# A change to a kernel

A Trainium2 kernel in raw Bass. Each change is traced through the code before it is run; then its result is given, and at the end why.

## The inputs

From the reference program:

~~~python
D_MODEL = 1024
BATCH = 1
SEQ = 256
DEPTH = 2
GRID_W = 64
CTX_LEN = 256
HEAD_DIM = 64
NA_HEADS = 8
NA_WIN_H = 8
NA_WIN_W = 16
GQA_Q_HEADS = 8
GQA_KV_HEADS = 2
GQA_REP = GQA_Q_HEADS // GQA_KV_HEADS
NA_WIDTH = NA_HEADS * HEAD_DIM
GQA_Q_WIDTH = GQA_Q_HEADS * HEAD_DIM
GQA_KV_WIDTH = GQA_KV_HEADS * HEAD_DIM
IN_SIZES = (NA_WIDTH, NA_WIDTH, NA_WIDTH, GQA_Q_WIDTH, GQA_KV_WIDTH, GQA_KV_WIDTH, D_MODEL, D_MODEL)
IN_COLS = sum(IN_SIZES)
IN_SPLITS = tuple(int(v) for v in np.cumsum(IN_SIZES)[:-1])
D_FF = -(-(8 * D_MODEL) // (3 * 256)) * 256
Q_BLOCK = 128
ROPE_THETA = 10000.0
EPS = 1e-6
SCALE = HEAD_DIM ** -0.5
CHUNK = 64
N_HEADS_FOX = 6
N_HEADS_SB = 5
N_HEADS_DSA = 5
W_FOX = N_HEADS_FOX * HEAD_DIM
W_SB = N_HEADS_SB * HEAD_DIM
W_DSA = N_HEADS_DSA * HEAD_DIM
KV_LATENT = 128
N_IDX_HEADS = 4
IDX_DIM = 64
TOPK_MAX = 256
ROPE_THETA_2 = 500000.0
ROPE_DIM = HEAD_DIM // 4
D_FF_2 = 2816
N_BRANCH = 3
_drawn_inputs = setup_inputs
def setup_inputs(seed=0):
    out = dict(first_inputs(seed))
    for name, value in second_inputs(seed + 1).items():
        if name != "x":
            out[name + "_2"] = value
    return out
def setup_inputs(seed=0):
    import zlib
    import numpy as np
    out = dict(_drawn_inputs(seed))
    spreads = {}
    factors = {'norm1': 4.241,
     'na_rpb': 4.119,
     'q_gain': 8.0,
     'k_gain': 7.967,
     'g_ffn1_2': 3.015,
     'g_kv_latent_2': 7.344,
     'g_idx_k_2': 4.015,
     'g_ffn2_2': 4.574,
     'g_final_2': 2.772}
    for name, (base, spread) in spreads.items():
        noise = np.random.default_rng([zlib.crc32(name.encode()), seed]).standard_normal(out[name].shape)
        drawn = base * np.exp(spread * noise) if base else spread * noise
        out[name] = __import__('jax').numpy.asarray(drawn.astype(out[name].dtype))
    for name, factor in factors.items():
        out[name] = (out[name] * factor).astype(out[name].dtype)
    return out
~~~

## The kernel

This version passes the check below. Parts that the changes do not touch are left out, as marked.

~~~python
import itertools
from contextlib import ExitStack
import concourse.bass as bass
import numpy as np
from concourse import mybir
F32 = mybir.dt.float32
F32R = mybir.dt.float32r
ALU = mybir.AluOpType
ACT = mybir.ActivationFunctionType
AX_X = mybir.AxisListType.X
P = 128
S = 256
# ... lines 13 to 15 left out
DEPTH = 2
GRID_W = 64
WIN_W = 16
# ... lines 19 to 28 left out
SLOT = 2048
# ... lines 30 to 32 left out
T_BANKS = (5, 6)
# ... lines 34 to 47 left out
for _block, _names in (
        (0, (("ident", P), ("sum_heads", 6 * 16), ("sum_kv", 2 * 16), ("row_sel", 8), ("vec_sel", 64), ("spread", 6 * P))),
# ... lines 50 to 58 left out
def constants():
# ... lines 60 to 72 left out
    put("spread", p[:, None] == np.arange(6 * P)[None] // DH)
# ... lines 74 to 96 left out
    q = (np.arange(2)[None, :, None] * P + p[:, None, None])
    k = t[None, None, :]
    start = np.clip(q % GRID_W - WIN_W // 2, 0, GRID_W - WIN_W)
    inside = (k % GRID_W >= start) & (k % GRID_W < start + WIN_W)
    put("na_mask", np.where(inside, 0.0, NEG))
    put("causal", np.where(k <= q, 0.0, NEG))
    adm = k // 64 <= q // 64
    put("adm_cap", np.where(adm, BIG, NEG))
    put("strict", np.where(q < k, 0.0, NEG).reshape(P, 2 * S)[:, np.r_[0:S, S + P:2 * S]])
    put("tri", q <= k)
    put("later", p[:, None] >= p[None, :])
    return con
class Fill:
    def __init__(self, bank, room, full, taken):
        self.bank, self.room, self.full, self.taken = bank, room, full, taken
class Piece:
    def __init__(self, n, s, src, length):
        self.n, self.s, self.length = n, s, length
# ... lines 115 to 120 stand in the diff
        self.full, self.taken, self.lin, self.counts = [0] * 8, [0] * 8, 0, {}
        self.in_slot, self.held = [0] * RING, None
    def add(self, kind, **kw):
        self.items.append(dict(kind=kind, **kw))
        return self.items[-1]
    def fill(self, bank, takers=1):
        f = Fill(bank, self.taken[bank], self.full[bank] + 1, self.taken[bank] + takers)
        self.full[bank], self.taken[bank] = f.full, f.taken
        return f
    def linear(self):
        self.lin += 1
        if (self.lin - 1) % LIN == self.held:
            self.lin += 1
        return self.fill((self.lin - 1) % LIN)
    def piece(self, src, length, split=True):
        p = Piece(len(self.pieces), len(self.splits) if split else None, src, length)
        self.in_slot[p.slot] += 16 * len(p.srcs)
        p.landed = self.in_slot[p.slot]
        self.pieces.append(p)
# ... lines 140 to 142 left out
    def count(self, name, n=1):
        self.counts[name] = self.counts.get(name, 0) + n
        return self.counts[name]
    def look_ahead(self):
        done = 0
        for p in self.pieces:
# ... lines 149 to 154 left out
            p.ahead = done
def hybrid_kernel(nc, xt, vec_d, con_d, tables_d, rpb, w, out):
    with ExitStack() as ctx:
        def sb(name, n, kind=F32):
            return ctx.enter_context(nc.sbuf_tensor(name, [P, n], kind))
        def over(name, n, at, kind=F32R):
            return nc.alloc_sbuf_tensor_at(name, [P, n], kind, offset=at)
# ... lines 162 to 227 left out
        def normed(st, c):
            return y1[:, c * SQ:(c + 1) * SQ] if st["ahead"] else tmp[c % 4]
# ... lines 230 to 282 left out
        plan = Plan()
        add, fill, linear, piece, count = plan.add, plan.fill, plan.linear, plan.piece, plan.count
# ... lines 285 to 303 left out
        def mod_rows(l, units):
# ... lines 305 to 312 left out
            for j, vecs in units:
                f = fill(MOD_BANK)
                for c in range(KC):
                    behind()
                    half = c // 4
                    m = add("mod_acc", c=c, vecs=vecs, acc=count("mod_acc", 2 * vecs), before=summed_by.get(half if vecs == 1 else 1),
                            **loaded[len(own)])
                    own.append(m)
                    if c % 4 == 3:
                        total = dict(j=j, half=half, vecs=vecs, f=f, acc=m["acc"], sums=None if half else count("mod_sums"))
# ... lines 323 to 328 left out
        def mod_loads(l, js, bufs, after=None, src=mod_src):
            for i in range(KC * len(js)):
                k = len(loaded)
                loaded.append(dict(buf=bufs[k % 2], slot=k % 2, landed=16 * (k // 2 + 1)))
                yield add("mod_load", src=src(l, js[i // KC], i % KC), before=own[k - 2] if k > 1 else None,
                          after=after if i < 2 else None, **loaded[k])
        def some(unit, n):
            for _ in range(n):
                next(unit, None)
        def in_turn(unit, loads, n):
            for _ in range(n):
                next(unit, None)
                next(loads, None)
        def amps(l, which):
            add("amp", l=l, which=which, n=count("amp"))
        def sums(T, two=False):
            direct = dict(alone=turns_of[0] % 2, sq=plan.counts["squares"]) if last_alone[0] else {}
            return dict(T=T, two=two, added=plan.counts["sq_added"], f=fill(V_BANK), n=count("norm"), **direct)
        def spread(T, two=False):
            return dict(f2=fill(T_BANKS[0]), g=fill(T_BANKS[1]) if two else None)
        def half_norm(l, which, s, stride=SQ):
            n = dict(l=l, which=which, s=s, stride=stride, f2=fill(T_BANKS[s]), g=None, base=plan.counts["h"], y=plan.counts.get("norm_y", 0),
                     nf=plan.counts.get("norm_full", 0), odd=plan.counts.get("odd_lo", 0), **sums(S))
# ... lines 352 to 365 left out
        def by_stream(tiles, terms, g, src, l, which, among):
            def tile(p, c, m, s, **kw):
                return add("resid", pieces=[p], tiles=[(c, linear())], T=S, s=s, how="mod", parts=[[(0, at, k) for at, k in terms(m)]],
                           g=g, xd=[None], halves=None, nxt=[prep(c, S, "stats", s=s)], src=src, **kw)
            last = tiles[-1][0]
            for i, (p, c, m) in enumerate(tiles):
                tile(p, c, m, 0, quiet=i > 0, hold=p is last)
            x = half_norm(l, which, 0)
            add("half_row", n=x)
            for (p, c, m), (mids, first, behind) in zip(tiles, among):
                half_chunks(x, *first)
                tile(p, c, m, 1, quiet=True, mids={at: (what, x) for at, what in mids})
                for what in behind:
                    if isinstance(what, str):
                        add(what, p=last)
# ... lines 381 to 389 left out
        def full_norm(T, l, which, ahead=False):
            n = dict(sums(T), **spread(T))
            n = dict(l=l, which=which, base=plan.counts.get("h", 0), y=plan.counts.get("norm_y", 0),
                     nf=plan.counts.get("norm_full", 0), ahead=ahead, **n)
            if ahead:
                return add("norm_row", **n)
            apply_norm(n)
        def apply_norm(n):
            T = n["T"]
            add("apply" if n["ahead"] else "norm", **{k: x for k, x in n.items() if k != "kind"})
# ... lines 400 to 403 left out
        def prep(c, T, kind, g=None, s=None):
            wide = kind in ("final", "wide")
            kind = "defer" if kind == "wide" else kind
            k = 2 if kind == "final" else 1
            j = turns_of[0] = turns_of[0] + 1 if c or s else 0
            alone = last_alone[0] = c == KC - 1 and (kind == "defer" or kind == "stats" and (s is not None or T == S))
            d = dict(c=c, T=T, kind=kind, g=g, s=s, j=j, wide=wide, alone=alone, sq=count("squares", k), added=count("sq_added", 1 if c and not alone else 0))
            free_at[j % 2] = (free_at[j % 2][1], d["added"])
            d["free"] = free_at[j % 2][0] if j >= 3 else None
            if kind in ("defer", "final"):
                d["h"] = count("h")
            return d
        def feat(name, src, chunks, T, length=SLOT, fresh=None, norm=None, l=0):
            p = piece(src, length)
            together = fresh is not None and not norm
            both = [linear() for _ in chunks] if together else []
            for i, c in enumerate(chunks):
                f = both[i] if together else linear()
                feats[name, c] = f
                if norm:
                    norm.update((spread if i else sums)(**norm["of"]))
                add("feat", name=name, p=p, c=c, i=i, n=len(chunks), T=T, f=f, fresh=fresh if i == 0 else None, norm=norm, l=l,
                    tiles=[f] if not together else [] if i else both, stride=S if name[0] == "2" else SQ)
                yield c
        def run_all(*tiles):
            for t in tiles:
                for _ in t:
                    pass
        def tok(name, src, n, length, cols, T, dst, scaled=False, n_out=None):
# ... lines 433 to 435 left out
            add("tok", pieces=ps_, cols=cols, T=T, dst=dst, fs=fs, scaled=scaled, n=n_out or cols)
        def gate_up(src, i, T, fresh=None, norm=None, scaled=False, wide=False):
            p = piece(src, SLOT)
            a = linear()
            if norm:
                norm.update(sums(**norm["of"]))
            u = linear()
            if norm:
                norm.update(spread(**norm["of"]))
            add("gate_up", p=p, i=i, T=T, a=a, u=u, fresh=fresh, norm=norm, n=count("hid"), late=i > 0, scaled=count("gate_in") if scaled else None,
                wide=wide, silu=count("silu") if wide else None, halves=count("halves", 2) if wide else None, prev=last_u[0])
            last_u[0] = u
        last_prep = [None]
        def resid(srcs, tiles, T, how, parts, g=None, nxt=None):
            pieces, tiles = [piece(s, n) for s, n in srcs], [(c, linear()) for c in tiles]
            wide = how in ("half", "mod_wide")
            xd = [count("x_done") if wide else None for _ in tiles]
            halves = count("halves") if wide else None
            nxt = [prep(c, T, *nxt) if nxt else None for c, _ in tiles]
            add("resid", pieces=pieces, tiles=tiles, T=T, how=how, parts=parts, g=g, xd=xd, halves=halves, nxt=nxt,
                last=last_prep[0] if wide and tiles[0][0] else None)
            last_prep[0] = nxt[-1]
        def attention(pairs):
            steps = []
            for p in pairs:
                p["steps"] = []
                for t in range(2):
                    a = count("step") - 1
                    p["steps"].append(dict(p=p, t=t, a=a, nk=P if p["causal"] and t == 0 else p["nk"],
# ... lines 465 to 471 stand in the diff
                    return
                for c, args in g["split"]:
                    add("y_split", args=args, n=count("y"), after=c["V"], pad=c.get("pad"))
                g["split"] = []
                g["i"] += 1
                if i < len(steps):
                    steps[i]["S"] = [fill(S_BANKS[h]) for h in range(steps[i]["p"]["heads"])]
                if 3 <= i < len(steps) + 3 and steps[i - 3]["t"] == 1:
                    p = steps[i - 3]["p"]
                    p["V"] = fill(V_BANK)
                    if p["done"]:
                        g["split"].append((p, p["done"]))
# ... lines 484 to 490 stand in the diff
        def head_norm(chunks, sel, root, low=(0,) * 6):
            return dict(chunks=chunks, sel=sel, root=root, low=low, T=chunks[0][2], n=count("hnorm"), sq=[count("hsquares") for _ in chunks])
        def head_squares(hn, *which):
            for i in which:
                add("head_squares", hn=hn, i=i)
        def head_sums(hn):
            hn["f"] = fill(T_BANKS[0])
            add("head_sums", hn=hn)
        def head_spread(hn, *which):
            for i in which:
                hn["last"] = fill(T_BANKS[i % 2])
                add("head_spread", hn=hn, i=i, f=hn["last"])
        def first_tiles(f):
            n = dict(sq=count("squares", KC), f=fill(V_BANK), f2=fill(T_BANKS[0]), T=SQ, two=False, n=count("norm"), ahead=True)
            tiles = [(piece(f[i], SLOT), [linear(), linear() if i == 0 else fill(T_BANKS[1])]) for i in range(2)]
            order = [(i, half) for half in range(2) for i in range(2)]
            n.update(y=0, y_taken=n["f2"], h=0)
            count("h", KC)
            count("norm_y", KC - 1)
            count("sq_added", 0)
            banks = [[fill(b) for b in (MOD_BANK, TURN_BANK)] for _ in range(2)]
            turned = [fill(V_BANK) for _ in range(2)]
# ... lines 513 to 517 left out
            def turn(half):
                add("first_turn", half=half, of=banks[half], f=turned[half])
                n["amp", half] = count("amp")
            def split(j):
                i, half = order[j]
                add("first_split", p=tiles[i][0], half=half, j=j)
# ... lines 524 to 526 left out
            def parts(i, *chunks):
                for c in chunks:
                    add("first_part", p=tiles[i][0], fs=tiles[i][1], c=c, j=order.index((i, c // 4)), n=n)
# ... lines 530 to 534 left out
            turn(0)
# ... lines 536 to 547 left out
            turn(1)
# ... lines 549 to 552 left out
            return banks[1][1], tiles
        def first_tiles_out(tiles):
            for i, (p, fs) in enumerate(tiles):
                if i:
                    add("ahead", p=p)
# ... lines 558 to 560 left out
        def first_block(l):
            last = l == DEPTH - 1
            T = S if last else SQ
# ... lines 564 to 570 left out
            q = [feat("gq", f[4 + i], [2 * i, 2 * i + 1], T, fresh=fresh - KC if last and i == 0 else None) for i in range(2)]
            k = feat("gk", f[6].rearrange("p (k n) -> p k n", k=KC)[:, :, DH:DH + P], [0], SQ, length=KC * P, fresh=fresh if last else None)
            nq = [feat("naq", f[i], [2 * i, 2 * i + 1], T) for i in range(2)] if last else []
# ... lines 574 to 577 left out
            def na_pair(i, q0, k0, nk):
                return dict(q=naq[:, i * 512 + q0:i * 512 + q0 + S], k=nak[:, i * 512 + k0:i * 512 + k0 + nk], nk=nk, heads=2,
# ... lines 580 to 582 left out
            def gq_pair(i, q0, k0, nk):
                g = i // 2
                return dict(q=gq[:, i * 512 + q0:i * 512 + q0 + S], k=gk, key_at=lambda h: (0 if h == g else SQ) + k0, nk=nk, heads=2,
# ... lines 586 to 600 left out
            for u in range(8) if last else (0, 1, 4, 5, 2, 3):
                gate_tiles.append(feat("gate", f[7 + u], [2 * u, 2 * u + 1], T, l=l))
            def gate():
                for t in gate_tiles:
                    for c in t:
                        yield c
            gates = gate()
            if l == 0:
                first_tiles_out(first)
                run_all(*nk)
                add("tables", n=1, after=feats["nak", 0])
                add("na_bias", l=0, n=0, after=feats["nak", 0])
                vals = values()
                next(vals)
                tok("nav", w["w_nav"][l], 2, SLOT, 512, SQ, nav)
                next(vals)
                g = attention([na_pair(i, 0, 0, SQ) for i in range(4)] + [na_pair(i, S, S, S) for i in range(4)])
                for t in [k] + q:
# ... lines 619 to 684 stand in the diff
                    a["p"] = plan.items[-1]["p"]
                plan.items[-1].update(mids={18: ("sums", ny), 30: ("spread", ny)}, odd=nx["odd"])
                next(q[0])
                half_chunks(ny, 5, KC + 2)
                run_all(*q)
                for _ in k:
                    plan.items[-1]["odd"] = ny["odd"]
                add("na_bias", l=1, n=1, after=plan.items[-1]["f"])
                hn = head_norm(norm_chunks(), "sum_heads", hroot)
                head_squares(hn, 0, 1)
                run_all(nq[0])
                head_squares(hn, 2, 3)
                run_all(nq[1])
                head_squares(hn, 4)
                run_all(nk[0])
                head_sums(hn)
                run_all(nk[1])
                head_spread(hn, 0, 1, 2)
                vals = values()
                next(vals)
                head_spread(hn, 3, 4)
                tok("nav", w["w_nav"][l], 2, SLOT, 512, SQ, nav)
                next(vals)
                rope(ropes, 1, need=(hn["last"],))
                add("keys_swap", n=plan.counts["rope"] - 4)
                g = attention([na_pair(i, 0, 0, SQ) for i in range(4)] + [gq_pair(i, 0, 0, SQ) for i in range(4)])
            while g["i"] < len(g["steps"]) + 4:
                att(g)
                next(gates, None)
            run_all(gates)
            amps(l, 1)
            for u in range(4):
                pp = piece(w["pab"][l][u], SLOT)
                prods = [[linear() for b in range(2)] for m in range(2)]
                add("merge1", T=T, u=u, l=l, pp=pp, prods=prods, y=plan.counts["y"] - 8, mg=plan.counts.get("mg", 0),
                    sig=count("sig", 4))
                count("mg", 2)
            if l == 0:
                mods = units[1, 0] = mod_rows(1, ((0, 2), (1, 1), (2, 1)))
                units[1] = mod_loads(1, range(3), (bias_t[:, 0:SLOT], bias_t[:, SLOT:2 * SLOT]), src=mod_half)
                some(units[1], 2)
            src = (h_hi, h_lo, SQ, "mg", plan.counts["mg"] - KC)
            for u in range(4 if last else 2):
                resid([(w["wo"][l][u], SLOT)], (2 * u, 2 * u + 1), T, "mod",
                      [[(0, (k * 2 + m) * P, k) for k in range(KC)] for m in range(2)], (l, 16), ("stats", None, 0 if last else None))
                plan.items[-1].update(src=src)
            if last:
# ... lines 732 to 737 left out
            nx, ny, nxt = by_stream([(wo[m // 2], 4 + m, m % 2) for m in range(4)], lambda m: [((k * 2 + m) * P, k) for k in range(KC)],
                                    (l, 16), src, l, 1,
                                    (([(18, "sums")], (0, 0), ()), ([(0, "spread")], (0, 3), ("ahead_hi", (3, 5), "ahead_lo", (5, 6))),
                                     ((), (6, 6), ((6, 8),)), ((), (8, 9), ((9, KC + 2),))))
            half_chunks(ny, 5, KC + 2)
            for half in range(2):
                for i in range(FT // 2):
                    gate_up(w["ffn_in"][l][half * FT // 2 + i], i, T)
                    if half == i == 0:
                        g = plan.items[-1]
                        for a in nxt:
                            a["p"] = g["p"]
                        g.update(streams=(nx, ny), mids={18: ("sums", ny), 30: ("spread", ny)})
                    in_turn(mods, units[1], 1 if i else 0)
                add("hidden", T=T, n=plan.counts["hid"], i=FT // 2 - 1, prev=last_u[0], silu=None)
                down = w["ffn_out"][l]
                for c in range(6 if half else KC):
# ... lines 755 to 757 left out
                    plan.items[-1].update(src=src)
                    in_turn(mods, units[1], 1 if half else 0)
            out2 = [piece(down[2 * c + 1], 11 * P) for c in (6, 7)]
            amps(1, 0)
            units[1, 1] = by_stream([(out2[m], 6 + m, m) for m in range(2)], lambda m: [(k * P, k) for k in range(11)], (l, 40), src, 1, 0,
                                    (([(14, "sums"), (30, "spread")], (0, 0), ((0, 2), "ahead_hi", (2, 5), "ahead_lo", (5, 7))),
                                     ((), (7, 8), ((8, KC + 2),))))
        def ffn(w_in, w_out, how, g, nxt, fresh=None, norm=None, odd=None):
            for i in range(FT):
                gate_up(w_in[i], i, S, fresh=fresh if i == 0 else None, norm=norm if i == 0 else None, scaled=how == "half", wide=True)
                if i == 0:
                    plan.items[-1]["odd"] = odd
                if i == 0 and norm and norm["of"].get("two"):
                    add("x_scaled", base=plan.counts["h"], squares=plan.counts["squares"])
            add("hidden", T=S, n=plan.counts["hid"], i=FT - 1, prev=last_u[0], silu=plan.counts["silu"])
            for c in range(KC):
                resid([(w_out[2 * c + k], 11 * P) for k in range(2)], (c,), S, how,
                      [[(k // 11, (k % 11) * P, k) for k in range(FT)]], g, nxt)
                plan.items[-1].update(src=(hid_hi, hid_lo, S, "hid", plan.counts["hid"] - FT))
        def defer(two=False):
            return dict(of=dict(T=S, two=two))
        def second_block(l):
# ... lines 780 to 792 left out
            def index(t):
                add("index", t=t, after=plan.counts["rope"], twice=plan.counts["key_twice"], fs=[fill(T_BANKS[h % 2]) for h in range(4)],
                    n=[count("relu") for _ in range(4)])
# ... lines 796 to 815 left out
            head_squares(hn, 0, 1)
            t = chunks(2)
            next(t)
# ... lines 819 to 822 left out
            next(t)
# ... lines 824 to 826 left out
            next(t)
            kv = [fill(b) for b in (T_BANKS[0], T_BANKS[1], V_BANK)]
            add("kvup", l=l, fs=kv, need=hn["last"])
            kv_last[0] = kv[-1]
            rope([(feat2, KX * S, DH), (feat2, QI * S, 0), (feat2, (QI + 1) * S, 0)], 2, need=(hn["last"],))
# ... lines 832 to 837 left out
            next(t)
# ... lines 839 to 845 left out
            next(t)
# ... lines 847 to 851 left out
            next(t)
# ... lines 853 to 865 left out
            def fox_pair(i):
                return dict(q=feat2[:, i * S:(i + 1) * S], k=feat2[:, (3 + i) * S:(4 + i) * S], nk=S, heads=2, after=(feats[f"va{l}", 0], fc(5)),
                            v=lambda c, h: va2[:, c * 384 + (2 * i + h) * DH:c * 384 + (2 * i + h + 1) * DH], own=foxes, done=y2_of(i),
                            y=y2[:, i * S:(i + 1) * S], causal=True, bias=lambda h, t: (2 * i + h) * 512 + t * S, wide=False)
            def dsa_pair(i):
                return dict(q=feat2[:, (12, 13, QX)[i] * S:((12, 13, QX)[i] + 1) * S], k=kc2, low=DH if i == 2 else 0, nk=S, heads=2 if i < 2 else 1, after=(kv[-1],),
# ... lines 872 to 875 left out
            for u in range(12):
                for c in feat(f"2g{l}", f[9 + u], [2 * u, 2 * u + 1], S):
# ... lines 878 to 894 left out
                    elif c % 3 or c == 9:
                        if c == 5 or c == 7:
                            stick_split(c // 2 - 2)
                        att(g)
                    elif c == 6:
                        stick_split(2)
            att(g, 16)
            ydone = plan.counts["y"]
            for m in range(KC):
                p = piece(w["up"][l][m], 9 * P)
                add("merge2", m=m, p=p, fs=[linear() for _ in range(3)], y=ydone, mg=count("mg"), part=count("mg_part"),
                    sig=count("sig", 3))
            for u in range(4):
                resid([(w["out2"][l][u], SLOT)], (2 * u, 2 * u + 1), S, "plain",
                      [[(0, (k * 2 + m) * P, k) for k in range(KC)] for m in range(2)], None, ("wide", v("g_ffn2", 8 * l, 8)))
                plan.items[-1].update(src=(mg2_hi, mg2_lo, S, "mg", plan.counts["mg"] - KC))
# ... lines 911 to 918 left out
        add("end", **dict(sums(S), **spread(S)))
        plan.look_ahead()
        items, splits = plan.items, plan.splits
        block = ctx.enter_context(nc.Block())
        @block.sync
        def _(sp):
# ... lines 925 to 927 left out
            sp.dma_start(con[:, 0:CON["spread"][1]], con_d[:, 0:CON["spread"][1]]).then_inc(s_con, 16)
# ... lines 929 to 934 left out
            for p in plan.pieces:
                if p.n == 2:
                    first_mod(1)
                    sp.dma_start(con[:, CON["spread"][1]:], con_d[:, CON["spread"][1]:]).then_inc(s_spread, 16)
# ... lines 939 to 952 left out
        def _(pe):
            begun, hi_seen, lo_seen, spread_seen = set(), {}, {}, []
            pe.wait_ge(setup, 4)
            def unread(n):
                for _ in range(n):
# ... lines 958 to 968 left out
            def product(fs, n, groups, fresh=None, need=None, at_col=0, mids={}, more=False, hold=False, odd=None):
                for f in fs:
                    room(f)
                left = [3 * sum(len(terms) for _, terms in groups)] * len(fs)
                first, at_mm = left[0], 0
                for p, terms in groups:
                    hi_w, lo_w = w_hi[p.s % 2], ring_lo[p.slot]
                    by_chunk = fresh is not None or need
                    if by_chunk:
                        order = [(*parts, t, k) for t in terms for parts in (("hi", "hi"), ("lo", "hi"), ("hi", "lo")) for k in range(len(fs))]
                    else:
                        order = [("hi", part, t, 0) for t in terms for part in ("hi", "lo")] + [("lo", "hi", t, 0) for t in terms]
                    for wpart, part, (at, hi, lo, rows, c), k in order:
                        h = 1 if not by_chunk or at[k] + P > p.length // 2 else 0
                        for part_of, seen, ready in (("hi", hi_seen, w_hi_ready), ("lo", lo_seen, w_lo_ready)):
                            if wpart == part_of and seen.get(p.n, -1) < h:
                                seen[p.n] = h
                                pe.wait_ge(ready, 2 * p.s + h + 1)
                        if fresh is not None and wpart == "hi" and k == 0:
                            pe.wait_ge(h_hi_ready if part == "hi" else h_lo_ready, fresh - KC + c + 1)
                            if part == "lo" and c % 2 and odd is not None:
                                pe.wait_ge(odd_lo_ready, odd + c // 2 + 1)
# ... lines 991 to 997 stand in the diff
                        left[k] -= 1
                        if left[k] or more:
                            if not hold:
                                run(p, mm)
                        else:
                            mm.then_inc(psum_full[fs[k].bank], 1)
            def from_h(p, at, T, step, stride=None, o=0):
                stride = stride or T
                return [(p, [([c * step + a for a in at], at_T(h_hi, c, stride, o, T), at_T(h_lo, c, stride, o, T), P, c) for c in range(KC)])]
            def product_wide(fs, groups, fresh=None, need=None, odd=None):
                for f in fs:
                    room(f)
                by_chunk = fresh is not None or need
                n = 2 * sum(len(terms) for _, terms in groups)
                left = [n] * len(fs)
                for p, terms in groups:
                    order = [(wpart, *t) for wpart in ("hi", "lo") for t in terms]
                    if by_chunk:
                        order = [(wpart, *t) for t in terms for wpart in (("lo", "hi") if t[2] else ("hi", "lo"))]
                    for wpart, at, both, c in order:
                        h = 1 if not by_chunk or at + P > p.length // 2 else 0
                        seen, ready = (hi_seen, w_hi_ready) if wpart == "hi" else (lo_seen, w_lo_ready)
                        if seen.get(p.n, -1) < h:
# ... lines 1021 to 1031 left out
                        for q, f in enumerate(fs):
                            mm = pe.matmul(ps[f.bank][:, 0:cols], wt[:, at + q * P:at + q * P + P], both[:, 0:cols], start=left[q] == n,
                                           stop=left[q] == 1, skip_group_check=True)
                            left[q] -= 1
                            if left[q]:
# ... lines 1037 to 1039 left out
            def pe_sums(n):
# ... lines 1041 to 1043 left out
                o = n.get("s", 0) * S
# ... lines 1045 to 1051 left out
            def pe_spread(n):
                nt = n["T"] // P
                pe.wait_ge(rstd_ready, n["n"])
                for f, o in ((n["f2"], n.get("s", 0) * 2), (n["g"], nt)):
# ... lines 1056 to 1061 left out
            def pe_half_row(st):
                if st.get("pe"):
                    pe_norm(st["n"])
            def pe_norm(st):
                pe_sums(st)
                pe_spread(st)
            def pe_first_norm(st):
# ... lines 1069 to 1076 left out
                pe_spread(dict(n, g=None))
# ... lines 1078 to 1164 left out
            def pe_feat(st):
                if st["tiles"]:
                    product(st["tiles"], st["T"], from_h(st["p"], [(st["i"] + k) * P for k in range(len(st["tiles"]))], st["T"],
                                                         P * st["n"], st["stride"]), st["fresh"], mids=st.get("mids", {}), odd=st.get("odd"))
                if st["norm"]:
                    (pe_spread if st["i"] else pe_sums)(st["norm"])
            def pe_gate_up(st):
                if "streams" in st:
                    for s, n in enumerate(st["streams"]):
                        product([st["a"], st["u"]], S, from_h(st["p"], (0, P), S, S, SQ, s * S), n["base"] + KC, at_col=s * S,
                                mids=() if s else st["mids"], more=s == 0, odd=n["odd"])
# ... lines 1176 to 1180 left out
                for i, f in enumerate((st["a"], st["u"])):
                    if st["wide"]:
                        product_wide((f,), [(st["p"], [(c * S + i * P, h_hi[:, c * SQ:(c + 1) * SQ], c) for c in range(KC)])],
                                     st["fresh"] if i == 0 else None)
                        if st["norm"]:
                            (pe_sums if i == 0 else pe_spread)(st["norm"])
                        continue
                    product([f], st["T"], from_h(st["p"], (i * P,), st["T"], S), st["fresh"] if i == 0 else None)
                    if st["norm"]:
                        (pe_sums if i == 0 else pe_spread)(st["norm"])
            def pe_tok(st):
                T, cols, n = st["T"], st["cols"], len(st["pieces"])
                per = KC // n
                for j, p in enumerate(st["pieces"]):
# ... lines 1195 to 1210 left out
            def pe_head_sums(st):
# ... lines 1212 to 1214 left out
                for i, (_, _, T, _, _) in enumerate(hn["chunks"]):
# ... lines 1216 to 1219 left out
            def pe_head_spread(st):
# ... lines 1221 to 1227 left out
                pe.matmul(ps[f.bank][:, 0:T], cn("spread", i * P, i * P + P)[0:16, :], hn["root"][0:16, 0:T], start=True, stop=True)\
                    .then_inc(psum_full[f.bank], 1)
            def pe_rope(st):
                pe.wait_ge(s_tables, 16 * st["block"])
                taken(*st["need"])
                for buf, at, low, f, _ in st["chunks"]:
# ... lines 1234 to 1236 left out
            def pe_att(st):
                steps, at = st["steps"], st["i"]
                def scores(i):
# ... lines 1240 to 1247 left out
                    for h, f in enumerate(sp_["S"]):
                        room(f)
                        a = slice(DH * h + p.get("low", 0), DH * h + p.get("low", 0) + DH)
# ... lines 1251 to 1253 left out
                def turn(i):
                    sp_ = steps[i]
                    a = sp_["a"]
                    for h, f in enumerate(sp_["T"]):
                        pe.wait_ge(probs_r, 2 * a + h + 1)
                        room(f)
                        for c in range(sp_["nk"] // P):
                            o = (a % 2) * 1024 + h * 512 + c * P
                            mm = pe.transpose(ps[f.bank][:, c * P:(c + 1) * P], logits[:, o:o + P], ident)
                        mm.then_inc(psum_full[f.bank], 1)
# ... lines 1264 to 1283 left out
                if 2 <= at < len(steps) + 2:
                    turn(at - 2)
# ... lines 1286 to 1302 left out
            def pe_resid(st):
                hi, lo, stride, ready, base = st["src"]
                if st["halves"]:
                    (c, f), = st["tiles"]
                    groups = [(p, [(at, hid_both[:, i * SQ:(i + 1) * SQ], i) for j, at, i in st["parts"][0] if j == jp])
                              for jp, p in enumerate(st["pieces"])]
                    product_wide((f,), groups, need=(hid_ready, base) if c == 0 else None)
                    return
                tiles, parts = [[f] for _, f in st["tiles"]], [[[x] for x in p] for p in st["parts"]]
                first = st["tiles"][0][0] == 0
                if first and len(tiles) == 2:
                    tiles, parts = [tiles[0] + tiles[1]], [list(zip(*st["parts"]))]
                for m, fs in enumerate(tiles):
                    o = (st.get("s") or 0) * S
                    groups = [(p, [([x[1] for x in xs], at_T(hi, k, stride, o, st["T"]), at_T(lo, k, stride, o, st["T"]), P, k)
                                   for xs in parts[m] for i, _, k in xs[:1] if i == j]) for j, p in enumerate(st["pieces"])]
                    product(fs, st["T"], groups, mids=st.get("mids", {}), hold=st.get("hold", False), need=(mg_ready if ready == "mg" else hid_ready, base) if first and m == 0 else None)
# ... lines 1320 to 1363 left out
                pe.matmul(ps[f.bank][:, P:S], cn("later"), m[:, P:S], start=True, stop=False)
                pe.matmul(ps[f.bank][:, P:S], ones[:, :], m[:, S:384], start=False, stop=True)
                pe.matmul(ps[f.bank][:, S:384], cn("later"), m[:, S:384], start=True, stop=True).then_inc(psum_full[f.bank], 1)
            def pe_stick_pv(st):
                f = st["f"]
                room(f)
                for h in range(2 * st["i"], min(2 * st["i"] + 2, 5)):
                    pe.wait_ge(z_a, st["n"] + h + 1)
                    o = ps[f.bank][DH * (h % 2):DH * (h % 2) + DH, :]
                    z = logits[:, h * 384:(h + 1) * 384]
                    pe.matmul(o[:, 0:P], vb2[:, h * DH:(h + 1) * DH], z[:, 0:P], start=True, stop=True, skip_group_check=True)
                    pe.matmul(o[:, P:S], vb2[:, h * DH:(h + 1) * DH], z[:, P:S], start=True, stop=False, skip_group_check=True)
                    mm = pe.matmul(o[:, P:S], vb2[:, 384 + h * DH:384 + (h + 1) * DH], z[:, S:384], start=False, stop=True,
                                   skip_group_check=True)
                mm.then_inc(psum_full[f.bank], 1)
            do = dict(first_norm=pe_first_norm, first_mod=pe_first_mod, first_turn=pe_first_turn, first_part=pe_first_part,
                      half_row=pe_half_row, norm=pe_norm, norm_row=pe_norm, end=pe_norm, mod=pe_mod, mod_sum=pe_mod_sum, gv=pe_gv, mod_turn=pe_mod_turn, feat=pe_feat, gate_up=pe_gate_up, tok=pe_tok,
                      head_sums=pe_head_sums, head_spread=pe_head_spread, rope=pe_rope, att=pe_att, merge1=pe_merge1,
# ... lines 1382 to 1388 stand in the diff
            chain, split = [0], [0]
            def link(ins):
                chain[0] += 1
                ins.then_inc(act_chain, 1)
                act.wait_ge(act_chain, chain[0])
            def full(f):
                act.wait_ge(psum_full[f.bank], f.full)
            def taken(f):
                act.wait_ge(psum_taken[f.bank], f.taken)
            def ahead(p):
                while split[0] < p.ahead:
                    q = splits[split[0]]
                    split[0] += 1
                    act.wait_ge(landed[q.slot], q.landed)
                    if q.s >= 2:
                        act.wait_ge(piece_begun, splits[q.s - 2].n + 2)
                    n = q.length // 2
                    for h in range(2):
# ... lines 1407 to 1414 left out
            def act_prep(d):
                c, T = d["c"], d["T"]
                if d["kind"] in ("defer", "final"):
# ... lines 1418 to 1426 left out
                if d["kind"] == "final":
# ... lines 1428 to 1454 left out
            def act_root(n):
                f, nt = n["f"], n["T"] // P
                full(f)
                if not n["two"]:
                    o = n.get("s", 0) * 2
# ... lines 1460 to 1484 left out
            def act_apply(st):
# ... lines 1486 to 1490 left out
                for c in range(KC):
# ... lines 1492 to 1495 left out
                    if st["ahead"]:
# ... lines 1497 to 1504 left out
            def act_feat(st):
                ahead(st["p"])
# ... lines 1507 to 1511 left out
                dst = gates1(st["l"], c) if st["name"] == "gate" else at_T(
                    dict(naq=naq, nak=nak, gq=gq, gk=gk, gvf=spare)[st["name"]], c, SQ, 0, T)
# ... lines 1514 to 1516 left out
            def act_tok(st):
                for p in st["pieces"]:
                    ahead(p)
# ... lines 1520 to 1523 left out
            def act_ahead(st):
                ahead(st["p"])
# ... lines 1526 to 1539 left out
            def act_gate_up(st):
                ahead(st["p"])
# ... lines 1542 to 1565 left out
            def act_resid(st):
                if st["halves"]:
                    ((c, f),), (d,), (n,) = st["tiles"], st["nxt"], st["xd"]
                    for p, e in zip(st["pieces"], (st["last"], None)):
                        ahead(p)
# ... lines 1571 to 1578 left out
                for p in () if st.get("quiet") else st["pieces"]:
                    ahead(p)
                for d, n, (_, f) in zip(st["nxt"], st["xd"], st["tiles"]):
# ... lines 1582 to 1585 left out
            def act_head_squares(st):
                hn, i = st["hn"], st["i"]
                buf, at, T, _, f = hn["chunks"][i]
# ... lines 1589 to 1629 left out
            def act_y_split(st):
                y, hi, _ = st["args"]
# ... lines 1632 to 1635 left out
            def act_merge1(st):
# ... lines 1637 to 1644 left out
                ahead(st["pp"])
# ... lines 1646 to 1650 left out
            def act_merge2(st):
# ... lines 1652 to 1661 left out
                ahead(st["p"])
# ... lines 1663 to 1711 left out
            do = dict(first_squares=act_first_squares, first_norm=act_first_norm, first_split=act_first_split, first_rows=act_first_rows, first_out=act_first_out,
                      half_row=act_half_row, half_chunk=act_half_chunk, norm=act_norm, norm_row=act_norm_row, apply=act_apply, gv=act_gv, ahead=act_ahead, ahead_hi=act_ahead, feat=act_feat, tok=act_tok, gate_up=act_gate_up,
                      hidden=act_hidden, resid=act_resid, head_squares=act_head_squares, head_sums=act_head_sums, keys_swap=act_keys_swap, att=act_att,
                      y_split=act_y_split, merge1=act_merge1, merge2=act_merge2, kvup=act_kvup, fox_ls=act_fox_ls, key_twice=act_key_twice, index=act_index,
                      stick_z=act_stick_z, stick_ln=act_stick_ln, stick_acc=act_stick_acc, stick_pv=act_stick_pv, end=act_end)
            for st in items:
                if st["kind"] in do:
                    do[st["kind"]](st)
        @block.gpsimd
        def _(pool):
# ... lines 1722 to 1724 left out
            def add_squares(d):
                if d and d["c"] and not d["alone"]:
                    j, o = d["j"], (d["s"] or 0) * S
                    n = o + (SQ if d["kind"] == "final" else d["T"])
# ... lines 1729 to 1742 left out
            def pool_mod_load(st):
# ... lines 1744 to 1746 left out
                if m and m["kind"] == "mod_acc":
# ... lines 1748 to 1807 left out
            do = dict(resid=pool_stats, half_chunk=pool_half_chunk, mod_load=pool_mod_load, na_bias=pool_na_bias, att=pool_att, merge1=pool_merge1,
                      merge2=pool_merge2, tables=pool_tables, kvup_load=pool_kvup_load)
            for st in items:
                if st["kind"] in do:
                    do[st["kind"]](st)
        @block.vector
        def _(dve):
# ... lines 1815 to 1823 left out
            def ahead(p, keep=0):
                while split[0] < 2 * p.ahead - keep:
# ... lines 1826 to 1891 left out
            def dve_ahead(st):
                ahead(st["p"])
# ... lines 1894 to 1898 left out
            def dve_mod_acc(st):
# ... lines 1900 to 1902 left out
                elif b:
                    dve.wait_ge(mod_sums, b["sums"])
# ... lines 1905 to 1941 left out
            def dve_recip(n):
                f, nt = n["f"], n["T"] // P
                taken(f)
                if not n["two"]:
                    o = n.get("s", 0) * 2
# ... lines 1947 to 2018 left out
            def dve_feat(st):
                ahead(st["p"])
# ... lines 2021 to 2033 left out
            def dve_tok(st):
                for p in st["pieces"]:
                    ahead(p)
# ... lines 2037 to 2049 left out
            def dve_gate_up(st):
                T, i, a, u = st["T"], st["i"], st["a"], st["u"]
                if st["wide"]:
                    ahead(st["p"], 0 if st["norm"] else 1)
# ... lines 2054 to 2061 left out
                    ahead(st["p"])
# ... lines 2063 to 2068 left out
                ahead(st["p"])
# ... lines 2070 to 2090 left out
            def dve_resid(st):
# ... lines 2092 to 2097 left out
                if st["halves"]:
                    ((c, f),), (d,) = st["tiles"], st["nxt"]
                    t = tmp[c % 4][:, 0:S]
                    for p, e in zip(st["pieces"], (st["last"], None)):
                        ahead(p)
# ... lines 2103 to 2115 left out
                for p in () if st.get("quiet") else st["pieces"]:
                    ahead(p)
                T = st["T"]
                for c, f in st["tiles"]:
# ... lines 2120 to 2122 left out
                    else:
                        l, g = st["g"]
                        for s in range(T // S) if st.get("s") is None else (st["s"],):
                            o, a = 2 * (g + c) + s, s * S if st.get("s") is None else 0
# ... lines 2127 to 2137 left out
            def dve_head_spread(st):
                f = st["f"]
                buf, at, T, gain, _ = st["hn"]["chunks"][st["i"]]
# ... lines 2141 to 2216 left out
            def dve_merge1(st):
# ... lines 2218 to 2223 left out
                for m in range(2):
# ... lines 2225 to 2233 left out
                    if m == 0:
                        ahead(st["pp"])
# ... lines 2236 to 2238 left out
            def dve_merge2(st):
# ... lines 2240 to 2242 left out
                for b, f in enumerate(st["fs"]):
# ... lines 2244 to 2246 left out
                    if b == 0:
                        ahead(st["p"], 1 if m == KC - 1 else 0)
                ahead(st["p"])
# ... lines 2250 to 2323 left out
            do = dict(first_squares=dve_first_squares, first_norm=dve_first_norm, first_scaled=dve_first_scaled, first_row=dve_first_row, first_turn=dve_first_turn, first_split=dve_first_split, first_rows=dve_first_rows,
                      mod=dve_mod, mod_acc=dve_mod_acc, mod_sum=dve_mod_sum, mod_turn=dve_mod_turn, amp=dve_amp, half_row=dve_half_row, half_chunk=dve_half_chunk, norm=dve_norm, norm_row=dve_norm_row, apply=dve_apply, ahead=dve_ahead, ahead_lo=dve_ahead, feat=dve_feat, tok=dve_tok, gate_up=dve_gate_up,
                      hidden=dve_hidden, x_scaled=dve_x_scaled, resid=dve_resid, head_sums=dve_head_sums,
                      head_spread=dve_head_spread, rope=dve_rope, att=dve_att, y_split=dve_y_split, merge1=dve_merge1,
# ... lines 2328 to 2330 left out
            for st in items:
                if st["kind"] in do:
                    do[st["kind"]](st)
def layout(inputs):
    a = {k: np.asarray(x) for k, x in inputs.items()}
# ... lines 2336 to 2356 left out
    parts2 = ("q_a", "k_a", "v_a", "f", "q_b", "k_b", "v_b", "q_c", "ckv", "q_i", "k_i", "w_i", "gates")
    def second_in(m):
        c = {n: m[:, at2[i]:at2[i + 1]] for i, n in enumerate(parts2)}
        feat = pairs(np.concatenate([c["q_a"], c["k_a"], pad(c["q_b"], 1, 384), pad(c["k_b"], 1, 384),
                                     pad(c["q_c"], 1, 384), c["ckv"], c["q_i"], c["gates"]], 1))
# ... lines 2362 to 2416 left out
    arrays.update({"w_" + n: np.stack(m) for n, m in weights.items()})
    return {n: np.ascontiguousarray(m) for n, m in arrays.items()}
def kernel(**inputs):
# ... lines 2420 to 2423 left out
    d = {n: nc.dram_tensor(n, m.shape, F32, kind="ExternalInput").ap() for n, m in arrays.items()}
    out = nc.dram_tensor("out", (P, KC, S), F32, kind="ExternalOutput").ap()
    hybrid_kernel(nc, d["xt"], d["vecs"], d["consts"], d["block_tables"], d["rpb"], {n[2:]: x for n, x in d.items() if n.startswith("w_")}, out)
    got = run(nc, [arrays], core_ids=[0]).results[0]["out"]
    return np.ascontiguousarray(got.transpose(2, 1, 0).reshape(1, S, D))
~~~

## The check

Each version is built for the chip and then run in the instruction-level simulator with its race detector on. The run must end, and the outputs must be finite and agree with the reference within bounds. A version can fail by a data race, a semaphore race, a deadlock, NaN or inf, wrong values, a read of memory that it has not written, or a refusal by the build. The simulator fills memory that was never written with NaN and refuses most reads of bytes that still belong to an earlier tile.

## Change 1, to the kernel above

~~~diff
--- before.py
+++ after.py
@@ -115,6 +115,9 @@
         self.srcs = src if isinstance(src, list) else [(0, length, src)]
         self.slot, self.landed = n % RING, 0
         self.ahead = 0
+class SplitTo:
+    def __init__(self, ahead):
+        self.ahead = ahead
 class Plan:
     def __init__(self):
         self.items, self.pieces, self.splits = [], [], []
@@ -465,7 +468,7 @@
                                            exp=count("exp", p["heads"]), first=p if t == 0 else {}))
                 steps += p["steps"]
             return dict(steps=steps, i=0, split=[])
-        def att(g, n=1):
+        def att(g, n=1, inside=False):
             for _ in range(n):
                 steps, i = g["steps"], g["i"]
                 if i >= len(steps) + 4:
@@ -484,7 +487,7 @@
                 if 2 <= i < len(steps) + 2:
                     steps[i - 2]["T"] = [fill(T_BANKS[h]) for h in range(steps[i - 2]["p"]["heads"])]
                 if i < len(steps) + 3:
-                    add("att", steps=steps, i=i)
+                    g["last"] = add("att", steps=steps, i=i, inside=inside)
         def rope(chunks, block, need=()):
             add("rope", block=block, chunks=[(b, a, low, fill(T_BANKS[i % 2]), count("rope")) for i, (b, a, low) in enumerate(chunks)],
                 need=need, tb=turned_by if block == 1 else turned_by2)
@@ -619,66 +622,57 @@
                     for _ in t:
                         att(g)
                 hn = head_norm(norm_chunks(), "sum_heads", hroot)
-                def mods(unit):
-                    some(unit, 2)
-                def turn(unit):
-                    plan.held = None
-                    some(unit, 1)
                 def held_unit(j):
                     f = linear()
                     plan.held = f.bank
                     return mod_unit(0, j, f=f)
-                def split_next():
-                    add("ahead", p=plan.pieces[-1])
+                def turn(unit):
+                    plan.held = None
+                    some(unit, 1)
+                split_of = []
+                def two_steps(last=True):
+                    att(g)
+                    att(g, inside=True)
+                    inside, opened = g["last"], None
+                    if last:
+                        opened = add("ahead", p=None)
+                    next(gates)
+                    host = plan.items[-1]
+                    host["mids"] = {12: ("att", inside)}
+                    for a in split_of:
+                        a["p"] = SplitTo(host["p"].s + 1)
+                    split_of[:] = [opened] if opened else []
                 unit = held_unit(1)
-                head_squares(hn, 0, 1, 2, 3)
-                att(g)
-                mods(unit)
-                head_squares(hn, 4)
-                att(g)
-                mods(unit)
+                head_squares(hn, 0, 1, 2)
+                two_steps()
+                head_squares(hn, 3, 4)
+                some(unit, 2)
+                two_steps()
                 head_sums(hn)
-                att(g)
-                mods(unit)
-                att(g)
-                mods(unit)
-                split_next()
+                some(unit, 2)
+                two_steps()
                 head_spread(hn, 0, 1, 2)
-                att(g)
-                turn(unit)
-                next(gates)
-                unit = held_unit(2)
+                some(unit, 2)
+                two_steps()
                 head_spread(hn, 3, 4)
-                att(g)
-                mods(unit)
-                split_next()
-                att(g)
-                next(gates)
+                some(unit, 2)
+                two_steps(last=False)
                 rope(ropes[:3], 1, need=(hn["last"],))
                 add("keys_swap", n=plan.counts["rope"] - 2)
-                att(g)
-                mods(unit)
-                split_next()
+                turn(unit)
+                unit = held_unit(2)
                 rope(ropes[3:], 1, need=(hn["last"],))
-                att(g)
-                next(gates)
-                att(g)
-                mods(unit)
-                split_next()
-                att(g)
-                next(gates)
                 g2 = attention([gq_pair(i, 0, 0, SQ) for i in range(4)] + [gq_pair(i, S, S, S) for i in range(4)])
                 g["steps"] += g2["steps"]
-                att(g)
-                mods(unit)
-                split_next()
-                att(g)
+                two_steps()
+                for _ in range(4):
+                    some(unit, 2)
+                    two_steps(last=False)
+                    two_steps()
                 turn(unit)
-                next(gates)
-                left, tiles = len(g["steps"]) + 4 - g["i"], 11
-                for i in range(left):
-                    att(g)
-                    some(gates, 1 if i == left - 3 else 0 if i == left - 1 else (i + 1) * tiles // left - i * tiles // left)
+                two_steps(last=False)
+                for a in split_of:
+                    a["p"] = SplitTo(0)
             else:
                 next(q[0])
                 for a in nxt:
@@ -991,7 +985,7 @@
                         if need and part == "hi" and wpart == "hi" and k == 0:
                             pe.wait_ge(need[0], need[1] + c + 1)
                         if at_mm in mids:
-                            dict(sums=pe_sums, spread=pe_spread)[mids[at_mm][0]](mids[at_mm][1])
+                            dict(sums=pe_sums, spread=pe_spread, att=pe_att)[mids[at_mm][0]](mids[at_mm][1])
                         at_mm += 1
                         mm = pe.matmul(ps[fs[k].bank][:, at_col:at_col + n], (hi_w if wpart == "hi" else lo_w)[0:rows, at[k]:at[k] + P],
                                        hi if part == "hi" else lo, start=left[k] == first, stop=left[k] == 1)
@@ -1382,7 +1376,7 @@
                       merge2=pe_merge2, resid=pe_resid, kvup=pe_kvup, fox_bias=pe_fox_bias, index=pe_index, stick_z=pe_stick_z,
                       stick_acc=pe_stick_acc, stick_pv=pe_stick_pv)
             for st in items:
-                if st["kind"] in do:
+                if st["kind"] in do and not st.get("inside"):
                     do[st["kind"]](st)
         @block.scalar
         def _(act):
~~~

### Trace

1. The hunks, in order.
   - `SplitTo`: a plain object holding only `ahead`.
   - `att(g, n, inside)`: marks the item `inside` and stores it in `g["last"]`. Its fills on `S_BANKS`, `T_BANKS` and `V_BANK` are unchanged.
   - Block 0, l == 0: the schedule becomes `two_steps`. Mod units, head norm, ropes, gate tiles and `ahead` items are reordered, so pieces, ring slots, linear banks and `held` fall in a new order.
   - `product`: `mids` accepts `att`.
   - TensorE's item loop skips items with `inside`.

2. Does every inside step reach TensorE exactly once? `two_steps` runs `att(g)`, `att(g, inside=True)`, an optional `ahead`, then `next(gates)`, and sets `host["mids"] = {12: ("att", inside)}`. `feat` yields directly after its `add("feat", ...)`, so `plan.items[-1]` is the feat. `pe_feat` passes `mids=st.get("mids", {})`. One tile has 3 × 8 = 24 products, so `at_mm` reaches 12 once. `tiles` would be empty only where `together` holds, which needs `fresh`, and the gate feats printed for l == 0 pass none. The first entries of `gate_tiles` come from lines left out.

3. Step counts. There are 8 na pairs and 8 gq pairs of 2 steps each, 32 in all, and `att` runs until i = 36.
   - `for t in [k] + q` gives 1 + 4 = 5 steps.
   - There are 15 `two_steps` calls: five, one after `g2`, eight in the loop, one last. They take i from 5 to 35. The last inside item has i = 34, which is below 35, so `add` runs and `g["last"]` is fresh.
   - The common `while` does i = 35, which adds no `att` item but flushes `y_split`, and then calls `next(gates, None)`.
   - The old code consumed 5 + 11 = 16 gates. The new code takes 15, plus one in the `while`. That agrees.

4. Is `g["steps"]` extended in time? Five `two_steps` bring i to 15. The extension comes before i = 15, and i = 16 needs the first gq step. Both rope halves precede it, and `keys_swap` still counts `plan.counts["rope"] - 2` after `ropes[:3]`. TensorE reads the same list object at emission, with length 32. In order.

5. Mod units. The old unit 1 had four `mods` (8 steps) and a `turn`. The new one has `some(unit, 2)` after squares 3 and 4, after the sums, and after each spread, then `turn`. Unit 2 has four in the loop, then `turn`. `held` is cleared in `turn` and set again in the `held_unit` that directly follows. `linear` skips the held bank, so a gate tile cannot land in an open mod group.

6. Can a mod piece fall between the two chunks of a gate tile? That would let `piece_begun` release `w_hi[p.s % 2]` too early. The listed gate tiles are 6 × 2 = 12 chunks, and 16 are consumed, so four come first, from lines left out. Hosts 5 and 6 then share a tile, as do 7 and 8, and so on. Between hosts 5 and 6 stand `turn` and `held_unit`, which takes a `linear` fill and creates the generator but adds no piece. In the loop, `some(unit, 2)` stands before hosts 7, 9, 11 and 13. The `last=False` calls sit at 5, 7, 9, 11, 13 and 15, exactly where the next chunk reuses its piece. The split never cuts through a pair.

7. Who splits a host's weights before TensorE needs them? This is the deadlock question. ScalarE and VectorE meet the inside `att` before the host feat, while TensorE meets it after 12 products of that host. If the host's split came only from its own `ahead(st["p"])`, ScalarE would wait for scores and TensorE for `w_hi_ready`.
   - Host 1: `split_of` is empty. Its piece directly follows q[1]'s, since unit 1's first step now comes after host 1. The split must come from q[1]'s `p.ahead`. The name and the old `split_next` suggest one piece ahead, but the lines of `look_ahead` are left out.
   - Host 2: `opened` of call 1 gets `SplitTo(host.s + 1)`, and that item sits before host 1 in every stream. It covers host 2's piece.
   - A middle trip, host 7: `opened` of call 6, before host 6, covers it. Host 8 reuses host 7's piece.
   - Host 15: covered by `opened` of call 14. Afterwards `split_of` is empty, so the final `SplitTo(0)` loop does nothing and no `p=None` remains.

8. Can the earlier `ahead` itself block? At call k it waits `landed` and `piece_begun >= splits[q.s - 2].n + 2`. For call 1 this is host 2's piece s + 1, whose buffer belonged to q[1]. The wait needs q[1].n + 2, met when TensorE begins host 1. Host 1 needs only its own split, and its inside step needs only items ScalarE and VectorE have already passed. For call 6, the buffer belonged to the piece of host 4, and host 5's piece is already begun. TensorE can also finish host k and begin the mods without this `ahead`, so ring slots drain. `RING` and the sync waits are left out, but no cycle shows.

9. PSUM fills. An inside step takes its S, T and V fills before the host, and the host takes one linear fill. Do the orders cross on one bank? T is 5 and 6; the remaining bank constants are left out. The existing `mids` already interleave V and T work with linear products. Later `head_spread` and `rope` fills on `T_BANKS` come after the host in both orders, so `full` counts rise in fill order. Matmuls complete in program order, as the Trainium skill states for TensorE, so `psum_full` increments follow.

10. Is the interrupted accumulation safe? `start` fires only on the first product and clears the host's bank. The Trainium skill limits that clearing to the bank written, so inside products in other banks leave the host's partial sum alone.

11. `y_split` is queued from the V fill of the preceding step, already issued by TensorE before the current inside step is awaited. VectorE's `ahead` needs only `.ahead`, which `SplitTo` has. Consecutive ropes also occur in block 1 with `rope(ropes, 1, ...)`, under the same `T_BANKS` counting.

12. Weighing: no printed line breaks. The riskiest point is host 1 being split before its inside step, closed only by q[1]'s look-ahead, which is not shown. For the other hosts `a["p"] = SplitTo(host["p"].s + 1)` closes it. Should that look-ahead fall short, a deadlock would come first. The forecast is a pass, with deadlock the main alternative.

Verdict before the run: it passes the check (chance of passing: 69 in 100).

### Result

The version passed the check. It also gave the right result on a Trainium2 chip.

## Why change 1 passed

A near version failed with a data race:

~~~text
PsumBankConflict: PSUM bank conflict (core 0): PE WRITE(ps7) and the earlier Activation READ(ps7) both use PSUM bank 7, partitions 0-31, and nothing orders them: the earlier instruction is Activation instruction #226 and engine PE is only synchronized with Activation instructions through #225.
Prior Instruction I-17904 : ACT Activation wait:S[psum7_full]>=20 out=[dt.float32@arena_set+13568:[[13824, 128], [1, 256]]] in=[dt.float32@ps7_set:[[512, 128], [1, 256]], 0, 1, 0] func=ActivationFunctionType.Copy  update:S[psum7_taken]++1
[cut]
~~~

From that version to this one:

~~~diff
--- before.py
+++ after.py
@@ -671,5 +671,4 @@
                     two_steps()
                 turn(unit)
-                two_steps(last=False)
                 two_steps(last=False)
                 for a in split_of:
~~~

The easiest break is the number of `two_steps` calls. Each hangs `g["last"]` inside a gate tile through `host["mids"] = {12: ("att", inside)}`, and `att` refreshes `g["last"]` only under `if i < len(steps) + 3`.

Five steps run first, and `len(steps)` is 32. Fifteen calls take i from 5 to 34, so the last inside item, i = 34, is new and TensorE issues it once. The common `while` does i = 35, which adds no `att` item.

The near version has a sixteenth call. There i = 35 adds no `att` item, and the next `att` meets `if i >= len(steps) + 4` at 36. `g["last"]` is still the i = 34 item, so TensorE issues it a second time inside another gate tile. Its V fill was numbered once, so `room(f)` asks only for the old taken count, which is already met. Nothing holds the second write behind the reader.

The message fits: PE writes ps7 while an Activation Copy of 256 columns, counted by `psum7_taken`, is unordered with it. That bank 7 is `V_BANK` is likely; the constant is not printed. The rule that decides it, one issue per numbered fill, comes from the code. The Trainium skill adds that a TensorE write against a ScalarE access of one bank and quadrant is a hardware error.

The trace in hindsight. The forecast was right. Step 3 decided it: 5 + 30 steps end at i = 34, "below 35, so `add` runs and `g["last"]` is fresh". The count holds: 5 + 1 + 8 + 1 = 15 calls, and 15 gates plus one in the `while` make 16, as the old 5 + 11. Step 12 ranked host 1's split as the riskiest point, whereas the near version broke at the count step 3 closed.

Steps 6, 7, 8, 9 and 11 rested partly on left-out lines: the first four gate chunks, `look_ahead`, the ring waits, the other banks and the `y_split` order. The pass settles the doubt about host 1's look-ahead for this build, and the chip run gave the right result.

To carry over. When a change nests a remembered item inside another through something like `g["last"]`, count the calls to the end and check that each one gets a freshly added item. A stale item issued again reuses fill numbers that are already met, so its bank waits hold nothing back.
